# Reordering the first PEER query matmuls on the tensor engine and the first group's expert-row gathers on the Pool queue

A Trainium2 kernel in raw Bass, reviewed for correctness before it was run.

## The reference

~~~python
import jax, jax.numpy as jnp
from jax import lax
import numpy as np
D_MODEL = 2048
BATCH = 1
SEQ = 256
DEPTH = 1
CHUNK = 64
EPS = 1e-6
GLA_HEADS = 4
GLA_WIDTH = D_MODEL // 2
GLA_DV = GLA_WIDTH // GLA_HEADS
GLA_DK = GLA_DV // 2
GLA_QK = GLA_HEADS * GLA_DK
GLA_GATE_RANK = 16
GLA_TAU = 16.0
MLSTM_HEADS = 4
MLSTM_WIDTH = D_MODEL - GLA_WIDTH
MLSTM_DV = MLSTM_WIDTH // MLSTM_HEADS
MLSTM_DK = MLSTM_DV // 2
MLSTM_QK = MLSTM_HEADS * MLSTM_DK
CONV_WIDTH = 4
IN_SPLITS = (GLA_QK, GLA_QK, GLA_WIDTH, GLA_WIDTH, GLA_GATE_RANK,
             MLSTM_QK, MLSTM_QK, MLSTM_WIDTH, MLSTM_WIDTH, MLSTM_HEADS, MLSTM_HEADS)
IN_COLS = sum(IN_SPLITS)
PEER_HEADS = 8
N_KEYS = 128
N_EXPERTS = N_KEYS * N_KEYS
PEER_QDIM = 256
PEER_TOPK = 16
PEER_BLOCK = 128
PLE_DIM = 256
kernel_name = "hybrid_gla_mlstm_peer_ple"
def rmsnorm(x, g):
    xf = x.astype(jnp.float32)
    y = xf * lax.rsqrt(jnp.mean(xf * xf, axis=-1, keepdims=True) + EPS)
    return (y * g.astype(jnp.float32)).astype(x.dtype)
def head_rmsnorm(h, g, n_heads):
    b, s, w = h.shape
    hh = h.reshape(b, s, n_heads, w // n_heads)
    hh = hh * lax.rsqrt(jnp.mean(hh * hh, axis=-1, keepdims=True) + EPS)
    return hh.reshape(b, s, w) * g.astype(jnp.float32)
def split_cols(proj):
    out, start = [], 0
    for n in IN_SPLITS:
        out.append(proj[..., start:start + n])
        start += n
    return out
def to_chunks(t, n_heads):
    b, s, w = t.shape
    t = t.reshape(b, s // CHUNK, CHUNK, n_heads, w // n_heads)
    return t.transpose(1, 0, 3, 2, 4).astype(jnp.float32)
def from_chunks(t):
    nc, b, h, l, d = t.shape
    return t.transpose(1, 0, 3, 2, 4).reshape(b, nc * l, h * d)
def gates_to_chunks(t):
    b, s, h = t.shape
    return t.reshape(b, s // CHUNK, CHUNK, h).transpose(1, 0, 3, 2).astype(jnp.float32)
def causal_dwconv(x, w, bias):
    out = lax.conv_general_dilated(
        x, w[:, None, :].astype(x.dtype), window_strides=(1,),
        padding=[(CONV_WIDTH - 1, 0)],
        dimension_numbers=('NWC', 'WIO', 'NWC'),
        feature_group_count=x.shape[-1])
    return out + bias.astype(x.dtype)
def gla_chunked(q, k, v, log_a):
    mask = jnp.tril(jnp.ones((CHUNK, CHUNK), dtype=bool))
    nb, nh = q.shape[1], q.shape[2]
    def step(state, inp):
        qc, kc, vc, gc = inp
        b = jnp.cumsum(gc, axis=2)
        diff = b[:, :, :, None, :] - b[:, :, None, :, :]
        decay = jnp.exp(jnp.where(mask[:, :, None], diff, -jnp.inf))
        scores = jnp.sum(qc[:, :, :, None, :] * kc[:, :, None, :, :] * decay, axis=-1)
        o = scores @ vc + jnp.einsum('bhid,bhdv->bhiv', qc * jnp.exp(b), state)
        b_last = b[:, :, -1, :]
        k_dec = kc * jnp.exp(b_last[:, :, None, :] - b)
        state = jnp.exp(b_last)[..., None] * state + jnp.einsum('bhjd,bhjv->bhdv', k_dec, vc)
        return state, o
    s0 = jnp.zeros((nb, nh, GLA_DK, GLA_DV), jnp.float32)
    _, o = lax.scan(step, s0, (q, k, v, log_a))
    return o
def mlstm_chunked(q, k, v, ig, logf):
    mask = jnp.tril(jnp.ones((CHUNK, CHUNK), dtype=bool))
    nb, nh = q.shape[1], q.shape[2]
    def step(carry, inp):
        c_st, n_st, m_st = carry
        qc, kc, vc, ic, fc = inp
        f_cum = jnp.cumsum(fc, axis=-1)
        dmat = jnp.where(mask, f_cum[..., :, None] - f_cum[..., None, :] + ic[..., None, :], -jnp.inf)
        inter = f_cum + m_st[..., None]
        m_row = jnp.maximum(jnp.max(dmat, axis=-1), inter)
        w = jnp.exp(dmat - m_row[..., None])
        s = jnp.einsum('bhid,bhjd->bhij', qc, kc) * w
        w_inter = jnp.exp(inter - m_row)
        num = s @ vc + w_inter[..., None] * jnp.einsum('bhid,bhdv->bhiv', qc, c_st)
        den = jnp.sum(s, axis=-1) + w_inter * jnp.einsum('bhid,bhd->bhi', qc, n_st)
        h = num / jnp.maximum(jnp.abs(den), jnp.exp(-m_row))[..., None]
        f_last = f_cum[..., -1]
        wlog = f_last[..., None] - f_cum + ic
        m_new = jnp.maximum(f_last + m_st, jnp.max(wlog, axis=-1))
        wk = jnp.exp(wlog - m_new[..., None])
        carry_dec = jnp.exp(f_last + m_st - m_new)
        c_st = carry_dec[..., None, None] * c_st + jnp.einsum('bhj,bhjd,bhjv->bhdv', wk, kc, vc)
        n_st = carry_dec[..., None] * n_st + jnp.einsum('bhj,bhjd->bhd', wk, kc)
        return (c_st, n_st, m_new), h
    init = (jnp.zeros((nb, nh, MLSTM_DK, MLSTM_DV), jnp.float32),
            jnp.zeros((nb, nh, MLSTM_DK), jnp.float32),
            jnp.zeros((nb, nh), jnp.float32))
    _, h = lax.scan(step, init, (q, k, v, ig, logf))
    return h
def token_mixers(xn, w_in, gla_gate_up, gla_gate_bias, gla_norm, conv_w, conv_b,
                 igate_bias, fgate_bias, mlstm_norm, w_out):
    gq, gk, gv, gg, glr, mq, mk, mv, mo, mi, mf = split_cols(xn @ w_in)
    log_a = jax.nn.log_sigmoid((glr @ gla_gate_up + gla_gate_bias).astype(jnp.float32)) / GLA_TAU
    o_gla = gla_chunked(to_chunks(gq, GLA_HEADS) * (GLA_DK ** -0.5), to_chunks(gk, GLA_HEADS),
                        to_chunks(gv, GLA_HEADS), to_chunks(log_a, GLA_HEADS))
    y_gla = head_rmsnorm(from_chunks(o_gla), gla_norm, GLA_HEADS) * jax.nn.silu(gg.astype(jnp.float32))
    qk = jax.nn.silu(causal_dwconv(jnp.concatenate([mq, mk], axis=-1), conv_w, conv_b))
    mq_c, mk_c = qk[..., :MLSTM_QK], qk[..., MLSTM_QK:]
    ig = gates_to_chunks(mi + igate_bias)
    logf = jax.nn.log_sigmoid(gates_to_chunks(mf + fgate_bias))
    h = mlstm_chunked(to_chunks(mq_c, MLSTM_HEADS), to_chunks(mk_c, MLSTM_HEADS) * (MLSTM_DK ** -0.5),
                      to_chunks(mv, MLSTM_HEADS), ig, logf)
    y_m = jax.nn.sigmoid(mo.astype(jnp.float32)) * head_rmsnorm(from_chunks(h), mlstm_norm, MLSTM_HEADS)
    y = jnp.concatenate([y_gla, y_m], axis=-1).astype(xn.dtype)
    return y @ w_out
def peer_ffn(xn, w_query, sub_keys, expert_u, expert_v):
    b, s, d = xn.shape
    xt = xn.reshape(-1, PEER_BLOCK, d)
    def block(xb):
        q = (xb @ w_query).reshape(PEER_BLOCK, PEER_HEADS, 2, PEER_QDIM // 2).astype(jnp.float32)
        sc = jnp.einsum('thpd,hpkd->thpk', q, sub_keys.astype(jnp.float32))
        sv, si = lax.top_k(sc, PEER_TOPK)
        cand = (sv[:, :, 0, :, None] + sv[:, :, 1, None, :]).reshape(PEER_BLOCK, PEER_HEADS, PEER_TOPK * PEER_TOPK)
        cidx = (si[:, :, 0, :, None] * N_KEYS + si[:, :, 1, None, :]).reshape(PEER_BLOCK, PEER_HEADS, PEER_TOPK * PEER_TOPK)
        top_s, pos = lax.top_k(cand, PEER_TOPK)
        idx = jnp.take_along_axis(cidx, pos, axis=-1)
        g = jax.nn.softmax(top_s, axis=-1)
        a = jax.nn.gelu(jnp.einsum('thkd,td->thk', expert_u[idx], xb).astype(jnp.float32))
        return jnp.einsum('thk,thkd->td', (g * a).astype(xb.dtype), expert_v[idx])
    return lax.map(block, xt).reshape(b, s, d)
def setup_inputs(seed: int = 0) -> dict:
    key = jax.random.key(seed)
    ks = jax.random.split(key, 24)
    f32 = jnp.float32
    def nrm(k, shape, scale):
        return jax.random.normal(k, shape, f32) * scale
    def gain(k, shape):
        return 1.0 + 0.02 * jax.random.normal(k, shape, f32)
    return {
        "x": nrm(ks[0], (BATCH, SEQ, D_MODEL), 1.0),
        "p": nrm(ks[1], (DEPTH, BATCH, SEQ, PLE_DIM), 1.0),
        "norm_mix": gain(ks[2], (DEPTH, D_MODEL)),
        "w_in": nrm(ks[3], (DEPTH, D_MODEL, IN_COLS), D_MODEL ** -0.5),
        "gla_gate_up": nrm(ks[4], (DEPTH, GLA_GATE_RANK, GLA_QK), GLA_GATE_RANK ** -0.5),
        "gla_gate_bias": nrm(ks[5], (DEPTH, GLA_QK), 0.1),
        "gla_norm": gain(ks[6], (DEPTH, GLA_WIDTH)),
        "mlstm_conv_w": nrm(ks[7], (DEPTH, CONV_WIDTH, 2 * MLSTM_QK), CONV_WIDTH ** -0.5),
        "mlstm_conv_b": nrm(ks[8], (DEPTH, 2 * MLSTM_QK), 0.02),
        "mlstm_igate_bias": nrm(ks[9], (DEPTH, MLSTM_HEADS), 0.1),
        "mlstm_fgate_bias": 3.0 + 3.0 * jax.random.uniform(ks[10], (DEPTH, MLSTM_HEADS), f32),
        "mlstm_norm": gain(ks[11], (DEPTH, MLSTM_WIDTH)),
        "w_out": nrm(ks[12], (DEPTH, GLA_WIDTH + MLSTM_WIDTH, D_MODEL), (GLA_WIDTH + MLSTM_WIDTH) ** -0.5),
        "norm_ffn": gain(ks[13], (DEPTH, D_MODEL)),
        "peer_query": nrm(ks[14], (DEPTH, D_MODEL, PEER_HEADS * PEER_QDIM), D_MODEL ** -0.5),
        "peer_sub_keys": nrm(ks[15], (DEPTH, PEER_HEADS, 2, N_KEYS, PEER_QDIM // 2), (PEER_QDIM // 2) ** -0.5),
        "peer_u": nrm(ks[16], (DEPTH, N_EXPERTS, D_MODEL), D_MODEL ** -0.5),
        "peer_v": nrm(ks[17], (DEPTH, N_EXPERTS, D_MODEL), 0.5),
        "norm_ple": gain(ks[18], (DEPTH, D_MODEL)),
        "w_ple": nrm(ks[19], (DEPTH, PLE_DIM, D_MODEL), PLE_DIM ** -0.5),
        "w_ple_gate": nrm(ks[20], (DEPTH, D_MODEL, D_MODEL), D_MODEL ** -0.5),
        "norm_final": gain(ks[21], (D_MODEL,)),
    }
def reference(x, p, norm_mix, w_in, gla_gate_up, gla_gate_bias, gla_norm, mlstm_conv_w,
              mlstm_conv_b, mlstm_igate_bias, mlstm_fgate_bias, mlstm_norm, w_out, norm_ffn,
              peer_query, peer_sub_keys, peer_u, peer_v, norm_ple, w_ple, w_ple_gate, norm_final):
    h = x
    for i in range(DEPTH):
        h = h + token_mixers(rmsnorm(h, norm_mix[i]), w_in[i], gla_gate_up[i], gla_gate_bias[i],
                             gla_norm[i], mlstm_conv_w[i], mlstm_conv_b[i], mlstm_igate_bias[i],
                             mlstm_fgate_bias[i], mlstm_norm[i], w_out[i])
        h = h + peer_ffn(rmsnorm(h, norm_ffn[i]), peer_query[i], peer_sub_keys[i], peer_u[i], peer_v[i])
        gate = jax.nn.sigmoid(rmsnorm(h, norm_ple[i]) @ w_ple_gate[i])
        h = h + gate * (p[i] @ w_ple[i])
    return rmsnorm(h, norm_final)
_drawn_inputs = setup_inputs
def setup_inputs(seed=0):
    import zlib
    import numpy as np
    out = dict(_drawn_inputs(seed))
    spreads = {}
    factors = {'gla_norm': 24.06,
     'mlstm_conv_b': 3.103,
     'mlstm_igate_bias': 64.0,
     'mlstm_norm': 26.463,
     'norm_ple': 200.0,
     'norm_final': 21.194,
     'norm_ffn': 9.271}
    for name, (base, spread) in spreads.items():
        noise = np.random.default_rng([zlib.crc32(name.encode()), seed]).standard_normal(out[name].shape)
        drawn = base * np.exp(spread * noise) if base else spread * noise
        out[name] = __import__('jax').numpy.asarray(drawn.astype(out[name].dtype))
    for name, factor in factors.items():
        out[name] = (out[name] * factor).astype(out[name].dtype)
    return out
~~~

## The kernel before

This version passed the check below.

Parts that the change does not touch are left out, as marked.

~~~python
from contextlib import ExitStack
import concourse.bass as bass
from concourse import mybir
F32 = mybir.dt.float32
F32R = mybir.dt.float32r
BF16 = mybir.dt.bfloat16
I32 = mybir.dt.int32
U32 = mybir.dt.uint32
U8 = mybir.dt.uint8
ALU = mybir.AluOpType
ACT = mybir.ActivationFunctionType
AXX = mybir.AxisListType.X
P = 128
def build(nc, x, p, norm_mix, w_in, gate_up, gate_bias, gla_norm, conv_w, conv_b, ig_bias, fg_bias,
          mlstm_norm, w_out, norm_ffn, peer_query, sub_keys, peer_u, peer_v, norm_ple, w_ple,
          w_ple_gate, norm_final, out):
    _, S, D = x.shape
    NB = S // P
    KT = D // P
    CW = 512
    NQ = 4
    KQ = KT // NQ
    EPS = 1e-6
    RANK, GQK = gate_up.shape[1:]
    H = 4
    DK = GQK // H
    DV = gla_norm.shape[1] // H
    W2 = H * DV
    TAU = 16.0
    KSC = float(DK) ** -0.5
    CONV = conv_w.shape[1]
    PH, NK = sub_keys.shape[1], sub_keys.shape[3]
    TOPK = 16
    G = NB * PH
    PLE = p.shape[3]
    LEVELS = P.bit_length() - 1
    DEEP = 4
    NEG = -3.0e38
    BIG = 1.0e30
    GLR = 2 * GQK + 2 * W2
    C2 = GLR + RANK
    GATES = C2 + 2 * GQK + 2 * W2
    NSM = RANK + 2 * H
    NA = (GLR + GATES - C2) // CW
    ND = D // CW
# ... lines 46 to 50 left out
    with ctx:
        KB = 1024
# ... lines 53 to 79 left out
        NPAR = 4 * KT + 4 + CONV * 8 + 8
# ... lines 81 to 174 left out
        def pair(name):
            return ctx.enter_context(nc.psum_tensor(name, [P, 2 * CW], F32))
        acc = [pair("acc0"), pair("acc1")]
        mix = [pair("mix0"), pair("mix1")]
        def sem(name):
            return ctx.enter_context(nc.semaphore(name))
# ... lines 181 to 198 left out
        tap0_ready, conv_ready, silu_ready, rows_ready = (
            sem(n) for n in ("tap0_ready", "conv_ready", "silu_ready", "rows_ready"))
        out_copied = sem("out_copied")
        expo_ready, wexp_ready = sem("expo_ready"), sem("wexp_ready")
        denr_ready = sem("denr_ready")
        keyst_ready = sem("keyst_ready")
        tq_ready = sem("tq_ready")
        q_in = [sem(f"q_in{c}") for c in range(ND)]
        row_in, ones_ready, gain_ready = sem("row_in"), sem("ones_ready"), sem("gain_ready")
        u_slot_read, v_slot_read = sem("u_slot_read"), sem("v_slot_read")
        h_last, tq_first = sem("h_last"), sem("tq_first")
        out_first, rs_second = sem("out_first"), sem("rs_second")
        q_ready, qt_ready = sem("q_ready"), sem("qt_ready")
        q_first, qt_first, score_first, score_first_taken = (
            sem(n) for n in ("q_first", "qt_first", "score_first", "score_first_taken"))
        q_second, qt_second, score_second, score_second_taken = (
            sem(n) for n in ("q_second", "qt_second", "score_second", "score_second_taken"))
        score_ready, score_taken = sem("score_ready"), sem("score_taken")
        rs_ready = sem("rs_ready")
        xn2_ready, h_ready, h_chunk = sem("xn2_ready"), sem("h_ready"), sem("h_chunk")
        idx_ready, idx_taken, idx_moved = sem("idx_ready"), sem("idx_taken"), sem("idx_moved")
        u_in = [sem(f"u_in{i}") for i in range(DEEP)]
        v_in = [sem(f"v_in{i}") for i in range(DEEP)]
        v_free_dve = sem("v_free_dve")
        u_free, v_free = sem("u_free"), sem("v_free")
        top_ready, gelu_ready, w_ready, diag_ready = sem("top_ready"), sem("gelu_ready"), sem("w_ready"), sem("diag_ready")
        gelu_half, w_half = sem("gelu_half"), sem("w_half")
        exp_ready = sem("exp_ready")
        peer_ready, peer_half, peer_taken = sem("peer_ready"), sem("peer_half"), sem("peer_taken")
        pt_ready, ple_ready, gate_ready, gate_last = sem("pt_ready"), sem("ple_ready"), sem("gate_ready"), sem("gate_last")
        out_ready = [sem(f"out_ready{b}") for b in range(NB)]
        out_rest = [sem(f"out_rest{b}") for b in range(NB)]
        gate_first = sem("gate_first")
        out_done = sem("out_done")
        names = ["par"] + [f"tA{i}" for i in range(4)] + ["parx", "sm", "rsb", "smt", "z"]
        names += ["lvd", "cols", "mbc"] + [f"lv{n}" for n in range(LEVELS + 1)] + ["go0", "go1"]
        names += ["ps", "psx", "mo0a", "mo0b", "mo1a", "mo1b"]
        names += [f"tB{i}" for i in range(4)] + ["tQ0", "key0", "key1", "tQ1", "tQ2", "tQ3"]
        n_before_peer = len(names)
        names += ["pt"] + [f"pl{c}" for c in range(ND)] + [f"tG{i}" for i in range(4)]
        M = {n: i for i, n in enumerate(names)}
        def ple_tile(c):
            return (ple01 if c < 2 else ple23)[:, c % 2, :, :]
        def mix_of(name):
            if name in ("tG2", "tG3"):
                return acc[int(name[-1]) - 2]
            return mix[M[name] % 2]
        def wait_mix(eng, name):
            eng.wait_ge(mix_ready, M[name] + 1)
        def free_sem(name):
            return mix_free[M[name] % 2]
        def take_mix(pe, name):
            m = M[name]
            if m >= n_before_peer and m < n_before_peer + 2:
                pe.wait_ge(peer_taken, 1)
            elif m >= 2:
                pe.wait_ge(mix_free[m % 2], m // 2)
        def item(phase, i):
            return (i % 2, i // 2) if phase == "B" else (i // 2, i % 2)
        small_t = y[0:2 * NSM, 0, 0:S]
        ones_pp, rs_row = stx[:, 0, :], stx[:, 1:3, :].rearrange("p b t -> p (b t)")
        def src_blocks(phase):
            return {"A": h, "B": y, "G": h}[phase]
        def part(t, phase, i):
            if phase == "A":
                return t[:, 4 * i:4 * i + 4, :]
            b, kh = item(phase, i)
            return t[:, kh * 8:kh * 8 + 8, b * P:(b + 1) * P]
        def staged(phase, i):
            if phase == "A":
                return tfp[:, i % 2, :, :].rearrange("p (k b) t -> p k (b t)", b=NB)
            return t_q[:, 4 * i:4 * i + 4, :] if phase == "Q" else (tfp_gate if phase == "G" else tfp)[:, i % 2, :, :]
        dve_picks = range(1, TOPK, 2)
        pe_picks = range(0, TOPK, 2)
        last_rows = [(False, 0), (False, 1), (True, 0), (True, 1), (False, 2), (True, 2), (True, 3), (False, 3),
                     (True, 4), (False, 4), (True, 5), (True, 6), (False, 5), (True, 7), (False, 6), (False, 7)]
        L0 = 11
        PH_NO = {"A": 0, "B": 1, "G": 2}
        HALF = 1280
        out_parts = [(out_ready, slice(0, HALF // 2)), (out_rest, slice(HALF, (HALF + D) // 2)),
                     (out_ready, slice(HALF // 2, HALF)), (out_rest, slice((HALF + D) // 2, D))]
        EARLY = 4
        AHEAD = 10
        FIRST = TOPK // 2
        first_v = [1, 2, 4, 5, 7, 8, 10, 11, 13, 14, 15]
        def tokens_of(phase):
            return (t_hi_gate, t_lo_gate) if phase == "G" else (t_hi, t_lo)
        def high_of(s):
            return wg_hi[(s - NQ * gG) % 3][:, :, :] if s >= NQ * gG else w_hi[:, s % 2, :, :]
        def low_of(s):
            return wg_lo[(s - NQ * gG) % 3][:, :, :] if s >= NQ * gG else w_lo[:, s % 2, :, :]
        def acc_of(g):
            return (mix + acc)[g - gG] if g >= gG else acc[g % 2]
        def query_slice(c, q):
            if c == ND - 1:
                return (qw_t[:, 0], qw_t[:, 1], qw_x[:, :, :], qw_n[:, :, :])[q]
            if c == 0:
                q = (q + 1) % NQ
            return (qw_u, qw_v, raw)[c][:, q, :, :]
        first_set = 1 - M["tQ3"] % 2
        first_q, first_sc = mix[first_set][:, 0:2 * P], mix[first_set][:, CW:CW + 2 * NK]
        first_row = sc[:, PH:, :].rearrange("p a n -> p (a n)")
        def row_u_tile(g, k):
            return first_row if isinstance(g, int) and g == k == 0 else u_ring[:, k % DEEP, :]
        def q_bank(hh):
            return (mix[1 - first_set] if hh in (2, 3) else acc[0])[:, (hh % 2) * CW:(hh % 2 + 1) * CW]
        def score_bank(hh):
            return acc[1][:, (hh % 2) * CW:(hh % 2 + 1) * CW]
        def qt_of(hh):
            return qt[:, 2 * (hh % 2):2 * (hh % 2) + 2, :]
        with nc.Block() as block:
            @block.sync
            def _(sp):
                def tokens_in(q):
                    cols = slice(q * CW, (q + 1) * CW)
                    for b in range(NB):
                        sp.dma_start(h[:, b, cols], x[0, b * P:(b + 1) * P, cols]).then_inc(x_in[q], 16)
                tokens_in(0)
                def stream(w, g0, n, col0):
                    quarter = slices(w)
                    def chunk(g, col):
                        for q in range(NQ):
                            sp.wait_ge(lo_done, g * NQ + q - NQ + 1)
                            sp.dma_start(raw[:, q, :, :], quarter[q][:, :, col]).then_inc(raw_in[q], 16)
                    with sp.Fori(0, n) as c:
                        chunk(c + g0, bass.ds(c * CW + col0, CW))
                quarter = slices(w_in[0])
                for q in range(NQ):
                    if q in (1, 2):
                        tokens_in(q)
                    if q == 2:
                        tokens_in(3)
                    if q == 0:
                        sp.dma_start(raw[:, 0, 0:KQ // 2, :], quarter[0][:, 0:KQ // 2, 0:CW]).then_inc(raw_first, 16)
                        sp.dma_start(raw[:, 0, KQ // 2:, :], quarter[0][:, KQ // 2:, 0:CW]).then_inc(raw_in[0], 16)
                    else:
                        sp.dma_start(raw[:, q, :, :], quarter[q][:, :, 0:CW]).then_inc(raw_in[q], 16)
                wv = w_in[0].rearrange("(k p) n -> p k n", p=P)
                sp.dma_start(wsm[:, :, 0:RANK], wv[:, :, GLR:GLR + RANK]).then_inc(wsm_in, 16)
                sp.dma_start(wsm[:, :, RANK:NSM], wv[:, :, GATES:GATES + 2 * H]).then_inc(wsm_in, 16)
                sp.dma_start(gup[:, :], gate_up[0]).then_inc(gup_in, 16)
                sp.dma_start(gbias[:, 0:1], ig_bias.rearrange("a h -> h a")).then_inc(gb_in, 16)
                sp.dma_start(gbias[:, 1:2], fg_bias.rearrange("a h -> h a")).then_inc(gb_in, 16)
                stream(w_in[0], 1, 1, CW)
                stream(w_in[0], 2, 2, C2)
                stream(w_in[0], 4, 2, 2 * GQK)
                stream(w_in[0], 6, 2, C2 + 2 * GQK)
                stream(w_in[0], 8, 2, 2 * GQK + W2)
                stream(w_in[0], 10, 2, C2 + 2 * GQK + W2)
                quarters = slices(peer_query[0])
                def query_load(c, q, done):
                    sp.dma_start(query_slice(c, q), quarters[q][:, :, c * CW:(c + 1) * CW]).then_inc(done, 16)
                stream(w_out[0], gB, 2, 0)
                sp.wait_ge(tlo_done, 8)
                for q in range(NQ):
                    query_load(0, q, q_in[0])
                query_load(3, 2, q_in[3])
                stream(w_out[0], gB + 2, 2, 2 * CW)
                for q in range(NQ):
                    sp.wait_ge(lo_done, (gG - 1) * NQ + q + 1)
                    query_load(2, q, q_in[2])
                sp.wait_ge(slice_used, NQ * gG - 2)
                query_load(3, 0, q_in[3])
                sp.wait_ge(slice_used, NQ * gG - 1)
                query_load(1, 0, q_in[1])
# ... lines 364 to 385 left out
            def _(pool):
# ... lines 387 to 390 left out
                pool.drain().then_inc(ident_ready, 1)
                nc.gpsimd.iota(it_i[:, :], pattern=[[1, P]], base=0, channel_multiplier=0)
                nc.gpsimd.iota(it_p[:, :], pattern=[[0, P]], base=0, channel_multiplier=1)
                nc.gpsimd.memset(cbias[:, :], 0.0)
                nc.gpsimd.memset(sel[:, :, :], 0.0)
                nc.gpsimd.memset(ones[:, :], 1.0)
                nc.gpsimd.memset(ones_pp, 1.0)
                nc.gpsimd.memset(cin[:, :, 0:CONV - 1], 0.0)
                pool.drain()
                nc.gpsimd.affine_select(out=cbias[:, :], in_=cbias[:, :], compare_op=ALU.is_ge, fill=BIG,
                                        base=0, pattern=[[1, P]], channel_multiplier=-1)
                nc.gpsimd.affine_select(out=sel[:, :, :], in_=sel[:, :, :], compare_op=ALU.not_equal, fill=1.0,
                                        base=0, pattern=[[-1, H], [0, P]], channel_multiplier=1)
                pool.drain().then_inc(const_ready, 1)
                pool.wait_ge(tlo_done, 8)
                pool.dma_start(keys[:, :, :], sub_keys[0].rearrange("h t k d -> k (h t) d")).then_inc(keys_in, 16)
                pool.dma_start(nrow[:, :], norm_ffn[0].partition_broadcast(P)).then_inc(nffn_in, 16)
                nc.gpsimd.iota(ti[:, 0, :], pattern=[[1, TOPK]], base=0, channel_multiplier=0)
                pool.drain()
                nc.gpsimd.tensor_copy(i16[:, :], ti[:, 0, :]).then_inc(const_ready, 1)
                u_rows, v_rows = peer_u[0], peer_v[0]
                def tock(i):
                    c = 2 * TOPK + i
                    nc.gpsimd.tensor_tensor(tick[:, c:c + 1], tick[:, c + 4:c + 5], tick[:, c + 4:c + 5], ALU.add)
                def step(g, e, up, down, lead=0):
                    if down:
                        pool.wait_ge(idx_taken, g)
                        tock(0)
                        nc.gpsimd.tensor_copy(idxv[:, e, :], idxu[:, 1 - e, :]).then_inc(idx_moved, 1)
                    if up:
                        pool.wait_ge(idx_ready, g + 1)
                        tock(1)
                        nc.gpsimd.tensor_copy(idxu[:, e, :], idxn[:, :]).then_inc(idx_taken, 1)
                        pool.wait_ge(idx_taken, g + 1)
                        tock(2)
                    if down:
                        pool.wait_ge(idx_moved, g)
                        tock(3)
                    for i in range(TOPK + lead):
                        if up and i < TOPK:
                            k = i
                            pool.wait_ge(u_free, g * TOPK + k + 1)
                            nc.gpsimd.tensor_tensor(tick[:, 2 * k:2 * k + 1], tick[:, 2 * TOPK + 4:2 * TOPK + 5], tick[:, 2 * TOPK + 5:2 * TOPK + 6], ALU.add)
                            nc.gpsimd.indirect_dma_start(
                                u_ring[:, k % DEEP, :], None, u_rows,
                                bass.IndirectOffsetOnAxis(idxu[:, e, k:k + 1], 0)).then_inc(u_in[k % DEEP], 16)
                        if down and i >= lead:
                            k = i - lead
                            pool.wait_ge(v_free, (g - 1) * TOPK + k + 1)
                            nc.gpsimd.tensor_tensor(tick[:, 2 * k + 1:2 * k + 2], tick[:, 2 * TOPK + 4:2 * TOPK + 5], tick[:, 2 * TOPK + 5:2 * TOPK + 6], ALU.add)
                            nc.gpsimd.indirect_dma_start(
                                v_ring[:, k % DEEP, :], None, v_rows,
                                bass.IndirectOffsetOnAxis(idxv[:, e, k:k + 1], 0)).then_inc(v_in[k % DEEP], 16)
                def row_u(g, e, k):
                    pool.wait_ge(u_free, g * TOPK + k + 1)
                    nc.gpsimd.indirect_dma_start(
                        row_u_tile(g, k), None, u_rows,
                        bass.IndirectOffsetOnAxis(idxu[:, e, k:k + 1], 0)).then_inc(u_in[k % DEEP], 16)
                def row_v(g, e, k):
                    pool.wait_ge(v_free, g * TOPK + k + 1)
                    nc.gpsimd.indirect_dma_start(
                        v_ring[:, k % DEEP, :], None, v_rows,
                        bass.IndirectOffsetOnAxis(idxv[:, e, k:k + 1], 0)).then_inc(v_in[k % DEEP], 16)
                def first_group():
                    pool.wait_ge(idx_ready, 1)
                    nc.gpsimd.tensor_copy(idxu[:, 0, :], idxn[:, :]).then_inc(idx_taken, 1)
                    pool.wait_ge(idx_taken, 1)
                    for k in range(AHEAD):
                        if k == 0:
                            pool.wait_ge(slice_used, NQ * gG)
                        elif k < DEEP:
                            pool.wait_ge(u_slot_read, k)
                        elif k == DEEP:
                            pool.wait_ge(q_ready, 2)
                        row_u(0, 0, k)
                        if k == DEEP - 1:
                            nc.gpsimd.tensor_copy(idxv[:, 1, :], idxu[:, 0, :]).then_inc(idx_moved, 1)
                    pool.wait_ge(idx_moved, 1)
                    for k in range(DEEP):
                        if k < DEEP - 1:
                            pool.wait_ge(v_slot_read, k + 1)
                        else:
                            pool.wait_ge(q_ready, 4)
                        row_v(0, 1, k)
                        for n in (AHEAD + 2 * k, AHEAD + 2 * k + 1):
                            if n < TOPK:
                                row_u(0, 0, n)
                def second_group():
                    pool.wait_ge(idx_ready, 2)
                    nc.gpsimd.tensor_copy(idxu[:, 1, :], idxn[:, :]).then_inc(idx_taken, 1)
                    pool.wait_ge(idx_taken, 2)
                    for k in range(TOPK):
                        if k == 0:
                            row_v(0, 1, DEEP)
                        row_u(1, 1, k)
                        if k in first_v:
                            row_v(0, 1, DEEP + 1 + first_v.index(k))
                nc.gpsimd.memset(tick[:, :], 0.0)
                pool.drain()
                first_group()
                second_group()
                with pool.Fori(2, PH, 2) as g:
                    step(g, 0, True, True)
                    step(g + 1, 1, True, True)
                pool.wait_ge(score_ready, PH)
                pool.dma_start(pin[:, :, :], p[0, 0].rearrange("(b q) n -> q b n", q=P)).then_inc(p_in, 16)
                pool.dma_start(wple[:, :, :], w_ple[0].rearrange("(k p) n -> p k n", p=P)).then_inc(wple_in, 16)
                with pool.Fori(PH, G - 2, 2) as g:
                    step(g, 0, True, True)
                    step(g + 1, 1, True, True)
                step(G - 2, 0, True, True)
                step(G - 1, 1, True, True, lead=2)
                pool.wait_ge(idx_taken, G)
                tock(0)
                nc.gpsimd.tensor_copy(idxv[:, 0, :], idxu[:, 1, :]).then_inc(idx_moved, 1)
                pool.wait_ge(idx_moved, G)
                tock(3)
                for for_pe, j in last_rows:
                    k = (pe_picks if for_pe else dve_picks)[j]
                    if for_pe:
                        pool.wait_ge(v_free, (G - 1) * TOPK + j + 1)
                    elif j < DEEP:
                        pool.wait_ge(u_free, G * TOPK + j + 1)
                    else:
                        pool.wait_ge(v_free_dve, j - DEEP + 1)
                    nc.gpsimd.tensor_tensor(tick[:, k:k + 1], tick[:, 2 * TOPK + 4:2 * TOPK + 5], tick[:, 2 * TOPK + 5:2 * TOPK + 6], ALU.add)
                    ring, landed = (v_ring, v_in) if for_pe else (u_ring, u_in)
                    nc.gpsimd.indirect_dma_start(
                        ring[:, j % DEEP, :], None, v_rows,
                        bass.IndirectOffsetOnAxis(idxv[:, 0, k:k + 1], 0)).then_inc(landed[j % DEEP], 16)
                pool.wait_ge(xn2_ready, NB)
                pool.dma_start(nrow[:, :], norm_final.partition_broadcast(P)).then_inc(nfin_in, 16)
            @block.scalar
            def _(act):
                def rms_square(src, junk, phase_no, b):
                    act.activation(junk, src, ACT.Square, accum_out=stat[:, 2 * phase_no + b:2 * phase_no + b + 1]).then_inc(ssq_ready, 1)
                def rms_sqrt(n, lo, hi):
                    act.wait_ge(var_ready, n)
                    act.activation(stat[:, 16 + lo:16 + hi], stat[:, 8 + lo:8 + hi], ACT.Sqrt).then_inc(sqrt_ready, 1)
                def t_hi_part(phase, items=range(4)):
                    no = PH_NO[phase]
                    for i in items:
                        act.wait_ge(tf_ready, 4 * no + i + 1)
                        act.activation(part(tokens_of(phase)[0], phase, i), staged(phase, i), ACT.Copy).then_inc(thi_done, 1)
                def split_hi(s):
                    g, q = s // NQ, s % NQ
                    act.wait_ge(raw_in[q], 16 * (g + 1))
                    if s >= NQ * gG + 3:
                        act.wait_ge(slice_used, s - 2)
                    elif 2 <= s < NQ * gG:
                        act.wait_ge(slice_used, s - 1)
                    act.activation(high_of(s), raw[:, q, :, :], ACT.Copy).then_inc(hi_done, 1)
                def copy_out(g, dst, func):
                    act.wait_ge(slice_used, NQ * (g + 1))
                    for b in range(NB):
                        src = acc_view(g)[:, b, :]
                        if len(dst.shape) == 4:
                            src = src.rearrange("p (h v) -> p h v", v=DV)
                        ins = act.activation(dst[:, b], src, func, scale=stat[:, 16 + b:17 + b])
                    ins.then_inc(acc_free[g % 2], 1)
                def acc_view(g):
                    return acc_of(g)[:, :].rearrange("p (b n) -> p b n", n=CW)
                def rows(dst0, vec, n, done=par_in):
                    act.dma_start(stack[dst0:dst0 + n, :], vec).then_inc(done, 16)
                rows(pM, norm_mix.rearrange("a (k p) -> (a k) p", p=P), KT, par_first)
                act.wait_ge(ident_ready, 1)
                act.activation(nwt[:, 7:8], ident[:, 0:1], ACT.Sqrt)
                rows(pG, gla_norm.rearrange("a (k p) -> (a k) p", p=P), KT // 2)
                rows(pG + KT // 2, mlstm_norm.rearrange("a (k p) -> (a k) p", p=P), KT // 2)
# ... lines 560 to 835 left out
            def _(dve):
                V = nc.vector
# ... lines 838 to 1179 left out
                STAGES = 12
# ... lines 1181 to 1464 left out
            def _(pe):
                T = nc.tensor
# ... lines 1467 to 1709 left out
                    r = s - NQ * gB
                    if r == 0:
                        transposes("B", (2, 3))
                    if r == 1:
                        pe.wait_ge(thi_done, 8)
                    if r in (5, 9, 13):
                        transpose_h(r // 4 - 1)
                    if r == 7:
                        for i in range(2):
                            take_mix(pe, f"key{i}")
                            pe.wait_ge(keys_in, 16)
                            for k in range(8):
                                ins = T.transpose(mix_of(f"key{i}")[:, k * P:(k + 1) * P], keys[:, i * 8 + k, :], ident[:, :])
                            ins.then_inc(mix_ready, 1)
                for g in range(gB, gG - 1):
                    chunk(g, out_slice, after_b)
                begin_chunk((gG - 1) % 2, (gG - 1) // 2)
                for q in range(NQ - 1):
                    out_slice(q, NQ * (gG - 1) + q + 1)
                    after_b(NQ * (gG - 1) + q)
                out_slice(NQ - 1, NQ * gG, (0,)).then_inc(out_first, 1)
                def query(hh, kts, blocks=range(NB)):
                    c = hh // 2
                    for kt in kts:
                        q, k = kt // KQ, kt % KQ
                        if hh >= 4 and kt == 0:
                            pe.wait_ge(qt_ready, hh - 1 if hh >= 6 else hh - 3)
                        if k == 0:
                            if kt == 0:
                                pe.wait_ge(q_in[c], 16 * NQ)
                        t0, t1 = blocks[0] * P, (blocks[-1] + 1) * P
                        for a in range(2):
                            n0 = (hh % 2) * 2 * P + a * P
                            into = first_q[:, a * P:(a + 1) * P] if hh == blocks[-1] == 0 else q_bank(hh)[:, a * S + t0:a * S + t1]
                            ins = T.matmul(into, query_slice(c, q)[:, k, n0:n0 + P], t_q[:, kt, t0:t1],
                                           start=(kt == 0 and a == 0), stop=(kt == KT - 1), skip_group_check=True)
                    return ins
                def first_query(q):
                    if q == 0:
                        last = max(m for m in range(n_before_peer) if m % 2 == first_set)
                        pe.wait_ge(mix_free[first_set], last // 2 + 1)
                    pe.wait_ge(tq_ready, q + 1)
                    return query(0, range(KQ * q, KQ * q + KQ), (0,))
                def first_pair(q):
                    ins = query(0, range(KQ * q, KQ * q + KQ), (1,))
                    if q == NQ - 1:
                        ins.then_inc(q_ready, 1)
                    ins = query(1, range(KQ * q, KQ * q + KQ), (1,))
                    ins.then_inc(u_slot_read if q < NQ - 1 else q_ready, 1)
                def score(hh, blocks):
                    for b in blocks:
                        for a in range(2):
                            into = first_sc if hh == b == 0 else score_bank(hh)[:, b * 2 * P:(b + 1) * 2 * P]
                            ins = T.matmul(into[:, a * P:(a + 1) * P], qt_of(hh)[:, a, b * P:(b + 1) * P],
                                           keyst[:, hh * 2 + a, :], start=True, stop=True)
                    return ins
                def scores(hh):
                    pe.wait_ge(qt_ready, hh + 1)
                    if hh == 1:
                        pe.wait_ge(score_second_taken, 1)
                    if hh >= 2:
                        pe.wait_ge(score_taken, hh - 1)
                    score(hh, range(hh < 2, NB)).then_inc(score_ready, 1)
                def last_transposes(b):
                    pe.wait_ge(h_last, b + 1)
                    for k in range(4):
                        ins = T.transpose(mix_of("tQ3")[:, b * CW + k * P:b * CW + (k + 1) * P],
                                          h[:, b, (KT - 4 + k) * P:(KT - 3 + k) * P], ident[:, :])
                    return ins
                first_query(0)
                take_mix(pe, "tQ3")
                last_transposes(0).then_inc(tq_first, 1)
                first_query(1)
                first_query(2)
                first_query(3).then_inc(q_first, 1)
                pe.wait_ge(acc_free[0], gG // 2)
                query(1, range(0, 2), (0,))
                pe.wait_ge(keyst_ready, 1)
                pe.wait_ge(qt_first, 1)
                score(0, (0,)).then_inc(score_first, 1)
                out_slice(NQ - 1, NQ * gG, (1,))
                query(1, range(2, KT), (0,)).then_inc(q_second, 1)
                query(0, range(0, 2), (1,))
                last_transposes(1).then_inc(mix_ready, 1)
                pe.wait_ge(acc_free[1], gG // 2)
                pe.wait_ge(qt_second, 1)
                score(1, (0,)).then_inc(score_second, 1)
                query(0, range(2, KQ), (1,))
                query(1, range(0, KQ), (1,)).then_inc(u_slot_read, 1)
                for q in range(1, NQ):
                    if q == NQ - 1:
                        pe.wait_ge(tq_ready, NQ + 1)
                    first_pair(q)
                for q in range(NQ):
                    if q == 0:
                        pe.wait_ge(mix_free[1 - first_set], M["tQ3"] // 2 + 1)
                    ins = query(2, range(KQ * q, KQ * q + KQ))
                    if q == NQ - 1:
                        ins.then_inc(q_ready, 1)
                    if q == 0:
                        scores(0)
                        scores(1)
                    query(3, range(KQ * q, KQ * q + KQ)).then_inc(v_slot_read if q < NQ - 1 else q_ready, 1)
                query(4, range(0, KQ))
                scores(2)
                scores(3)
                for b, pairs in enumerate((mix, acc)):
                    if b == 1:
                        pe.wait_ge(xn2_ready, NB)
                    if b == 0:
                        pe.wait_ge(score_first_taken, 1)
                        for i in range(2):
                            last = max(m for m in range(n_before_peer) if m % 2 == i)
                            pe.wait_ge(mix_free[i], last // 2 + 1)
                    for i in range(2):
                        for j in range(2):
                            T.matmul(pairs[i][:, j * CW:(j + 1) * CW], zero16[:, 0:P], zero16[:, :], start=True, stop=False, skip_group_check=True)
                    def down(g, picks, between=None, last=None):
                        for k in picks:
                            pe.wait_ge(diag_ready, g * TOPK + k + 1)
                            pe.wait_ge(v_in[k % DEEP], 16 * (TOPK // DEEP) * g + 16 * (k // DEEP + 1))
                            for j in range(4):
                                ins = T.matmul(pairs[j // 2][:, (j % 2) * CW:(j % 2 + 1) * CW], diag[:, k % DEEP, :],
                                               v_ring[:, k % DEEP, j * CW:(j + 1) * CW], start=False, stop=(k == last), skip_group_check=True)
                                if k == last and j % 2 == 1:
                                    ins.then_inc(peer_half, 1)
                            if k != last:
                                ins.then_inc(v_free, 1)
                            if between is not None:
                                between(k)
                    def query_between(g):
                        def between(k):
                            if g < PH - EARLY and (g > 0 or k >= KQ):
                                ins = query(EARLY + g, (k,))
                                if k == KT - 1:
                                    ins.then_inc(q_ready, 1)
                            if g > 0 and k == 1:
                                scores(EARLY + g - 1)
                        return between
                    if b == 0:
                        for g in range(PH - EARLY + 1):
                            down(g, range(TOPK), between=query_between(g))
                    with pe.Fori(b * PH + (PH - EARLY + 1) * (b == 0), (b + 1) * PH - (3 if b == NB - 1 else 2)) as g:
                        down(g, range(TOPK))
                    if b == 0:
                        def spread_gain(k):
                            if k != TOPK // 2:
                                return
                            pe.wait_ge(row_in, 16)
                            pe.wait_ge(ones_ready, 1)
                            for i in range(2):
                                for j in range(2):
                                    c0 = (2 * i + j) * CW
                                    ins = T.matmul(acc[i][:, j * CW:(j + 1) * CW], keyst[0:1, 0, :], nrow[0:1, c0:c0 + CW],
                                                   start=True, stop=True)
                                ins.then_inc(gain_ready, 1)
                        down(PH - 2, range(TOPK), between=spread_gain)
                        down(PH - 1, range(TOPK))
                    if b == NB - 1:
                        take_mix(pe, "pt")
                        pe.wait_ge(p_in, 16)
                        for bb in range(NB):
                            for k in range(PLE // P):
                                ins = T.transpose(mix_of("pt")[:, k * S + bb * P:k * S + (bb + 1) * P], pin[:, bb, k * P:(k + 1) * P], ident[:, :])
                        ins.then_inc(mix_ready, 1)
                        for c in range(ND):
                            down(G - 3, range(4 * c, 4 * c + 4))
                            take_mix(pe, f"pl{c}")
                            if c == 0:
                                pe.wait_ge(pt_ready, 1)
                                pe.wait_ge(wple_in, 16)
# ... lines 1881 to 1933 left out
_INS = ['x', 'p', 'norm_mix', 'w_in', 'gla_gate_up', 'gla_gate_bias', 'gla_norm', 'mlstm_conv_w', 'mlstm_conv_b',
        'mlstm_igate_bias', 'mlstm_fgate_bias', 'mlstm_norm', 'w_out', 'norm_ffn', 'peer_query', 'peer_sub_keys',
        'peer_u', 'peer_v', 'norm_ple', 'w_ple', 'w_ple_gate', 'norm_final']
def kernel(**inputs):
# ... lines 1938 to 1943 left out
    for name in _INS:
        a = _np.ascontiguousarray(inputs[name])
        arrays[f"in_{name}_dram"] = a
        args.append(nc.dram_tensor(f"in_{name}_dram", a.shape, _mybir.dt.from_np(a.dtype), kind="ExternalInput").ap())
    shape = tuple(inputs['x'].shape)
    args.append(nc.dram_tensor("out_0_dram", shape, _mybir.dt.float32, kind="ExternalOutput").ap())
# ... lines 1950 to 1953 left out
~~~

## The change

The change frees the first query-weight slot earlier, so that the expert-row gather that reuses it can start sooner. The block-1 products of heads 0 and 1 over the first quarter of the query weights now run as a unit right after head 1's block-0 query. The last token transposes and the second early score follow them. On the Pool queue, two fewer u rows are issued ahead, so each first v row goes out as soon as its slot is free, with the remaining u rows spread between them.

~~~diff
--- before.py
+++ after.py
@@ -277,9 +277,9 @@
         HALF = 1280
         out_parts = [(out_ready, slice(0, HALF // 2)), (out_rest, slice(HALF, (HALF + D) // 2)),
                      (out_ready, slice(HALF // 2, HALF)), (out_rest, slice((HALF + D) // 2, D))]
         EARLY = 4
-        AHEAD = 10
+        AHEAD = 8
         FIRST = TOPK // 2
         first_v = [1, 2, 4, 5, 7, 8, 10, 11, 13, 14, 15]
         def tokens_of(phase):
             return (t_hi_gate, t_lo_gate) if phase == "G" else (t_hi, t_lo)
@@ -469,13 +469,15 @@
                     for k in range(DEEP):
                         if k < DEEP - 1:
                             pool.wait_ge(v_slot_read, k + 1)
                         else:
+                            row_u(0, 0, TOPK - 2)
+                            row_u(0, 0, TOPK - 1)
                             pool.wait_ge(q_ready, 4)
                         row_v(0, 1, k)
-                        for n in (AHEAD + 2 * k, AHEAD + 2 * k + 1):
-                            if n < TOPK:
-                                row_u(0, 0, n)
+                        if k < DEEP - 1:
+                            row_u(0, 0, AHEAD + 2 * k)
+                            row_u(0, 0, AHEAD + 2 * k + 1)
                 def second_group():
                     pool.wait_ge(idx_ready, 2)
                     nc.gpsimd.tensor_copy(idxu[:, 1, :], idxn[:, :]).then_inc(idx_taken, 1)
                     pool.wait_ge(idx_taken, 2)
@@ -1788,15 +1790,14 @@
                 pe.wait_ge(qt_first, 1)
                 score(0, (0,)).then_inc(score_first, 1)
                 out_slice(NQ - 1, NQ * gG, (1,))
                 query(1, range(2, KT), (0,)).then_inc(q_second, 1)
-                query(0, range(0, 2), (1,))
+                query(0, range(0, KQ), (1,))
+                query(1, range(0, KQ), (1,)).then_inc(u_slot_read, 1)
                 last_transposes(1).then_inc(mix_ready, 1)
                 pe.wait_ge(acc_free[1], gG // 2)
                 pe.wait_ge(qt_second, 1)
                 score(1, (0,)).then_inc(score_second, 1)
-                query(0, range(2, KQ), (1,))
-                query(1, range(0, KQ), (1,)).then_inc(u_slot_read, 1)
                 for q in range(1, NQ):
                     if q == NQ - 1:
                         pe.wait_ge(tq_ready, NQ + 1)
                     first_pair(q)
~~~

## The check

The check is the build for the chip, then a run in the instruction-level simulator with its race detector on. The run must end, and the outputs must be finite and agree with the reference within bounds. The ways it can end:

A. it passes
B. a data race: two accesses to the same memory (SBUF, PSUM or DRAM) that nothing orders, a PSUM bank conflict among them
C. a semaphore race: a wait that different increments can meet, or an increment or clear that is not ordered with a wait and can change what the wait sees
D. deadlock or hang: instructions wait on each other for ever, whether the build finds the cycle, the simulator stops, or the run times out
E. NaN or inf turns up in an output or on the way
F. wrong values: finite, but they differ from the reference by more than the check allows
G. a read of memory that was never written or still holds another tile's data, or an access out of bounds
H. the build refuses the kernel: no space, an operand or instruction that the hardware rules do not allow, or a check of the builder such as low-precision accumulation
I. the chip stops the program with an error

## The review, before the run

**Pool row coverage.** With `AHEAD = 8`, the first loop issues u rows 0 to 7. Trips k=0, 1, 2 of the v loop issue rows 8/9, 10/11 and 12/13, and k=3 issues 14 and 15 before `pool.wait_ge(q_ready, 4)`. Every row from 0 to 15 is issued once and in order, so `u_in[k % DEEP]` still gets four increments of 16 per slot. The four v rows are unchanged.

**Pool waits.** Rows 8 and 9 now stand behind `v_slot_read` 1; before, rows 10 and 11 did. On the tensor engine that increment follows `scores(0)` and `scores(1)`, which need `qt_ready` 2, `score_second_taken` 1 and the release of tQ3's mix pair. A hang would come if the vector engine consumed row 8 before releasing tQ3's mix pair. Its code is not shown, but it would probably release the pair near the start. Rows 14 and 15 preceded the `q_ready` 4 wait before too. A small risk remains.

**Slot reuse.** Chunk 0 is rotated by `q = (q + 1) % NQ`, so quarter 0 lies in u slot 1. When `u_slot_read` reaches 1, heads 0 and 1 have read quarter 0 for both blocks. Row 1 may overwrite it. `first_pair(1)` and `first_pair(2)` release slots 2 and 3, and `q_ready` 2 releases slot 0. The count of increments is unchanged.

**Operands.** Block-1 tokens for k-tiles 0 to 3 are already needed by the old `query(0, range(0, 2), (1,))`; the last quarter still waits for `tq_ready` NQ+1. Nothing unwritten is read.

**Accumulation bits.** Head 1 block 1 begins with `start=True` at kt=0, a=0, which clears the bits of its bank. Block 0 of head 1 has finished accumulating by then, so its data survives, and a=1 overwrites on clear bits. The values would be right.

**PSUM banks: the place of least trust.** `q_bank(1)` is `acc[0][:, 512:1024]`, exactly one 2 KiB bank. Block 0 of head 1 occupies columns 0:128 and 256:384 of that bank; block 1 occupies 128:256 and 384:512.

`query(1, range(2, KT), (0,)).then_inc(q_second, 1)` tells another engine that block 0 may be copied to `qt`. That copy's completion is `qt_second`, which `score(1, (0,))` needs.

In the old order only `query(0, range(0, 2), (1,))` and the transposes ran before `pe.wait_ge(qt_second, 1)`. They write bank 0 of `acc[0]` and the tQ3 mix pair. Head 1's block-1 matmuls came after the wait, so the copy had left the bank.

Now `query(1, range(0, KQ), (1,)).then_inc(u_slot_read, 1)` stands before that wait. Between `q_second` and those eight matmuls there are only eight head-0 matmuls and `pe.wait_ge(q_in[c], 16 * NQ)`, which was met long before. Nothing orders the copy's read against the tensor engine's write in the same bank and on all four quadrants. Disjoint columns do not help: the Trainium skill's PSUM page says a matmul write and another engine's access collide per bank and quadrant. A head start of eight matmuls is timing, not order.

The rest of the kernel respects this rule. `scores(1)` waits for `score_second_taken` before writing the other half of the bank that holds the early second score. Head 0's early query goes to a separate pair through `first_q`. Out-projection blocks use separate banks.

**Other moved work.** `last_transposes(1)` writes bank 1 of the tQ3 pair while block 0 lies in bank 0, as before. `score(1, (0,))` still waits for `acc_free[1]` and `qt_second`. No dtype, shape or space changes.

A 0.14, B 0.75, C 0.02, D 0.05, E 0.01, F 0.01, G 0.01, H 0.005, I 0.005.

Forecast: B

## The result

The version failed with a data race.

~~~text
PsumBankConflict: PSUM bank conflict (core 0): Activation READ(acc0) and the earlier PE WRITE(acc0) both use PSUM bank 1, partitions 0-31, and nothing orders them: the earlier instruction is PE instruction #2270 and engine Activation is only synchronized with PE instructions through #2260. Two engines may not access one 2048-byte PSUM bank within the same 32-partition quadrant at the same time, reads included and whether or not their bytes overlap (here partitions 0-127 on PE and 0-127 on Activation): the bank is one single-ported RAM per partition and the hardware does not arbitrate. On trn2 the NEFF runs to completion and NRT reports TRAINIUM_NC_ERROR_TYPE_PSUM_COLLISION (NRT_EXEC_COMPLETED_WITH_ERR, code 1004), a colliding read can return corrupted data and a colliding Activation or DVE write is mostly dropped; measured for every pairing of a PE write, an Activation read or write and a DVE read or write in one block, clean across quadrants and across banks. Order the two with a semaphore wait, or put them on different banks. (neuron-cc's scheduler fences such pairs, in a pass concourse does not run; Tile serializes the accesses to each PSUM bank.)
Prior Instruction I-7369 :  PE Matmult out=[dt.float32@acc0_set+896:[[1024, 128], [1, 128]]] in=[dt.float32@t_q_99_set+128:[[4096, 128], [1, 128]], dt.float32@qw_u_103_set+2432:[[8192, 128], [1, 128]]] start_tensor_calc=False stop_tensor_calc=False tile_size=(128, 128) tile_position=(0, 0) 
Current Instruction I-2520 : ACT Activation wait:S[q_second]>=1 out=[dt.float32@qt_117_set+512:[[1024, 128], [256, 2], [1, 128]]] in=[dt.float32@acc0_set+512:[[1024, 128], [256, 2], [1, 128]], 0, 1, 0] func=ActivationFunctionType.Copy  update:S[qt_second]++1
~~~

## The repair

A later version passed the same check. Against the failing version:

~~~diff
--- before.py
+++ after.py
@@ -1786,22 +1786,22 @@
                 first_query(3).then_inc(q_first, 1)
                 pe.wait_ge(acc_free[0], gG // 2)
                 query(1, range(0, 2), (0,))
                 pe.wait_ge(keyst_ready, 1)
                 pe.wait_ge(qt_first, 1)
                 score(0, (0,)).then_inc(score_first, 1)
                 out_slice(NQ - 1, NQ * gG, (1,))
                 query(1, range(2, KT), (0,)).then_inc(q_second, 1)
                 query(0, range(0, KQ), (1,))
+                pe.wait_ge(qt_second, 1)
                 query(1, range(0, KQ), (1,)).then_inc(u_slot_read, 1)
                 last_transposes(1).then_inc(mix_ready, 1)
                 pe.wait_ge(acc_free[1], gG // 2)
-                pe.wait_ge(qt_second, 1)
                 score(1, (0,)).then_inc(score_second, 1)
                 for q in range(1, NQ):
                     if q == NQ - 1:
                         pe.wait_ge(tq_ready, NQ + 1)
                     first_pair(q)
                 for q in range(NQ):
                     if q == 0:
                         pe.wait_ge(mix_free[1 - first_set], M["tQ3"] // 2 + 1)
                     ins = query(2, range(KQ * q, KQ * q + KQ))
~~~

## Which parts matter

Each of these was run through the same check:

- only the part of the repair at lines 1795 to 1795 (from `query(1, range(0, KQ), (1,)).then_inc(u_slot_read, 1)`) of the failing version: passed the check
- only the part of the repair at lines 1798 to 1798 (from `pe.wait_ge(qt_second, 1)`) of the failing version: failed with a data race, as before

## Why

**The shared bank.** `q_bank(1)` is the second half of `acc[0]`: columns 512 to 1023, which is one 2 KiB bank of fp32. `query` writes `a * S + t0:a * S + t1`, with S = 256. Head 1's block 0 therefore occupies columns 512:640 and 768:896. Block 1 occupies 640:768 and 896:1024. The columns are disjoint, but the bank and all four partition quadrants are the same.

**The reader.** `query(1, range(2, KT), (0,)).then_inc(q_second, 1)` lets block 0 be copied out. The message shows that copy: an Activation with `wait:S[q_second]>=1`. It reads from `acc0_set+512` as two runs of 128 at step 256 and updates `S[qt_second]++1`. The wait it carries on the tensor engine is `q_second`, and the message finds it ordered no further than #2260. The increment that tells the tensor engine that the read is over is `qt_second`.

**The writer.** Before the change, head 1's block-1 matmuls came after `pe.wait_ge(qt_second, 1)`. The change moved `query(1, range(0, KQ), (1,)).then_inc(u_slot_read, 1)` above that wait.

The reported PE write goes to `acc0_set+896` = 512 + 256 + 128, so it is head 1, a=1, block 1. Its weight offset is 2432 = 2048 + 384: rotated slot 1, k=0, n0=384. It is thus the kt=0, a=1 matmul, the second of the moved query.

The numbers fit. `query(0, range(0, KQ), (1,))` issues 4 × 2 = 8 matmuls. If #2260 is the matmul that raises `q_second`, those eight are #2261 to #2268, and the moved query's first two are #2269 and #2270. The message names exactly #2270 and "only synchronized with PE instructions through #2260". In the simulated run that matmul had been recorded before the copy. The eight head-0 matmuls gave the copy time but no order.

**What is not at fault.** The eight head-0 matmuls write columns 128:256 and 384:512 of `acc[0]`, which is the other bank, so they may run beside the copy. The repair leaves them ahead of the wait. The Pool queue changes, `AHEAD = 8` and the new u and v row order, stay as they were in the version that passes.

**The repair.** The repair puts `pe.wait_ge(qt_second, 1)` just before the head-1 block-1 query and removes it from just before `score(1, (0,))`. The part at line 1795, the added wait, passed alone. The part at line 1798, the removal of the later wait, failed alone with a data race, as before.

The added wait is therefore the whole cure. It is real ordering: the matmuls cannot start until the copy's completion increment has arrived. It cannot close a cycle on `q_second`, which the tensor engine has already raised by then.

The removal is tidying. The earlier wait on the same engine still stands before `score(1, (0,))`, whose operand in `qt` the copy writes.

**Not settled.** The scalar engine's code around the copy is left out, so why it came after #2270 is not shown. Whether outputs would have been wrong in the failing version is not shown, since the check stopped first. What the added wait costs in time, by delaying this `u_slot_read` increment until after the copy, is not shown.

## On a chip

Yes, it can do harm if the accesses overlap in time. The Trainium skill's PSUM page reports that a TensorE write and a ScalarE read in one bank and quadrant raise `PSUM_COLLISION` (status 1004) even at disjoint columns, and that the colliding reader mostly gets wrong data, which here would be head 1's block-0 queries. That rests on the page and the tool message; whether the two would overlap in this kernel on a chip was not run.

## The review in hindsight

The review forecast B and named the right place. The deciding step was to compare, for each moved matmul, which side of `pe.wait_ge(qt_second, 1)` it stood on before and after. Before that it had worked out that `q_bank(1)` is exactly one bank, shared by head 1's two blocks.

Its remark that "A head start of eight matmuls is timing, not order" is what the message bears out, with #2260 synchronized and #2270 in conflict. It also refused to let disjoint columns close the suspicion, and separated the harmless head-0 query, in the other bank, from the harmful head-1 query.

It took the reader to be a copy released by `q_second` and completed by `qt_second`, without seeing that code. The message confirms both and adds that the engine is Activation. The Pool rows it checked play no part in the failure. One small slip shows: the old `query(0, range(0, 2), (1,))` reads k-tiles 0 and 1, not 0 to 3. It did not matter, since the version that passes still reads k-tiles 0 to 3 at that place with no added wait on the tokens.

## What to carry to other kernels

When matmuls move earlier on the tensor engine, list every wait they cross and ask which bank each wait was protecting. Such a wait may guard a bank that another engine is still reading as well as the operand of the next instruction. Work out the bank of each output slice in numbers: two engines that access disjoint columns of one 2 KiB bank at the same time still conflict within a quadrant. Unrelated work placed between the release and the next write is not an order; a wait on the reader's completion is.
